# Transformer block: dilated and sliding-window attention followed by group-routed mixture of experts

A Trainium2 kernel in Tile, and a series of changes to it. Each change is traced through the code, then its result is given.

The kernel takes 256 tokens of width 1024 through normalised projections, two attention branches and a router. A loop over 32 experts of 32 slots each follows. Expert weights stream as 192 chunks through a ring of SBUF slots, six chunks per expert, loaded by DMAs on the sync queue. For each expert the tensor engine forms gate, up and down products with the 128 partitions split into four 32-row strips. A one-hot matrix `ct` then scatters the rows into four PSUM accumulators `yacc`, which also receive the residual. The last expert runs `finish_last`, which ends in the final norm and the stores, and `general` redoes tokens over capacity under `tc.If`. Tile derives the semaphores from tile accesses, and generators stepped by `run` set the order in which the code writes its instructions.

## The inputs

The reference program's inputs, by name, type and shape:

~~~text
x: float32 [1, 256, 1024]
g_mix: float32 [1, 1024]
w_in: float32 [1, 1024, 7936]
sinks: float32 [1, 16]
w_br_dil: float32 [1, 512, 1024]
w_br_swa: float32 [1, 1024, 1024]
w_out: float32 [1, 1024, 1024]
g_ffn: float32 [1, 1024]
w_group: float32 [1, 1024, 4]
b_group: float32 [1, 4]
w_router: float32 [1, 1024, 32]
b_router: float32 [1, 32]
w_e_gate: float32 [1, 32, 1024, 512]
w_e_up: float32 [1, 32, 1024, 512]
w_e_down: float32 [1, 32, 512, 1024]
g_final: float32 [1024]
~~~

## The kernel

This version passes the check below. Parts that the changes do not touch are left out, as marked.

~~~python
from contextlib import ExitStack
import numpy as np
import concourse.bass as bass
import concourse.tile as tile
from concourse import mybir
from concourse._compat import with_exitstack
F32 = mybir.dt.float32
F32R = mybir.dt.float32r
I32 = mybir.dt.int32
U32 = mybir.dt.uint32
AF = mybir.ActivationFunctionType
ALU = mybir.AluOpType
AX = mybir.AxisListType
P = 128
T = 256
D = 1024
NT = T // P
NK = D // P
EPS = 1e-6
NE = 32
NG = 4
HID = 512
CAP = 32
REP = P // CAP
DIL_UNITS = (1, 4, 16)
DIL_BACK = (128, 128, 128)
O_QD, O_KD, O_VD, O_QS, O_KS, O_VS, O_GD, O_GS = 0, 1536, 3072, 4608, 5632, 5760, 5888, 6912
BIG = 1e30
WARM = 6
def _constants():
    p = np.arange(P)[:, None]
    c = np.arange(2 * P)[None, :]
    d1 = p + P - c
    def dist(delta, unit, back, ratio):
        ok = (delta >= 0) & (delta % unit == 0) & (delta <= back * unit)
        return np.where(ok, delta * ratio, BIG)
    ratio = [2.0 ** (-8.0 * g / 3.0) for g in range(3)]
    cols = []
# ... lines 39 to 45 left out
    ident = np.eye(P)
    tri = (p < np.arange(P)[None, :]).astype(np.float64)
    count = np.tile(np.arange(1, CAP + 1)[None, :], (P, 1))
    eidx = np.tile(np.arange(NE)[None, :], (P, 1))
    gwt = np.tile(BIG * np.array([4.0, 3.0, 2.0, 1.0])[None, :], (P, 1))
    half = np.arange(P) // 64
    qd = np.stack([-0.125 / _sig_dil(2 * a + half) for a in range(4)], axis=1)
    qs = np.stack([-0.125 / _sig_swa(2 * a + half) for a in range(8)], axis=1)
    small = np.concatenate([ident, tri, count, eidx, gwt, qd, qs], axis=1)
    return small.astype(np.float32), big.astype(np.float32)
def _sig_dil(i):
    return 2.0 ** (-(i + 1) / 3.0)
def _sig_swa(h):
    return 2.0 ** (-(h + 1) / 2.0)
C_ID, C_TRI, C_CNT, C_EIX, C_GWT, C_QD, C_QS = 0, 128, 256, 288, 320, 324, 328
C_SMALL = 336
C_DIL = 768
C_BIG = 1024
@with_exitstack
def tile_hybrid_block(
    ctx: ExitStack,
    tc: tile.TileContext,
    x, g_mix, w_in, w_kvs, sinks, w_br_dil, w_br_swa, w_out, g_ffn, w_group, b_group,
    w_router, b_router, w_e_gu, w_e_down, w_e_last, g_final, c_small, c_big, out,
):
    nc = tc.nc
    x, out = x[0], out[0]
    w_group, w_router = w_group[0], w_router[0]
    sb = ctx.enter_context(tc.tile_pool(name="sb", bufs=1))
    ps = ctx.enter_context(tc.tile_pool(name="ps", bufs=1, space=bass.MemoryType.PSUM))
    V, A, PE, SP = nc.vector, nc.scalar, nc.tensor, nc.sync
    def slot(i, shape, name, dt=F32):
        return sb.tile(shape, dt, tag=f"s{i}", name=name)
    quads = ps.tile([P, 4, 512], F32, tag="quad", name="quad")
    quad = [quads[:, g, :] for g in range(4)]
    acc4 = quads.rearrange("p g (t c) -> p g t c", t=NT)
    def bank(tag, shape, name):
        return ps.tile(shape, F32, tag=tag, name=name)
    def by_class(ap):
        return ap.rearrange("p (c j) -> p c j", c=4)
    def in_order(ap):
        return ap.rearrange("p (j c) -> p c j", c=4)
    ordered = [False]
    def mm(o, lhsT, rhs, start, stop):
        i = PE.matmul(o, lhsT, rhs, start=start, stop=stop, skip_group_check=True)
        if ordered[0]:
            tc.keep_in_program_order(i)
        return i
    def turn128(o, src):
        i = PE.transpose(o, src, ident)
        if ordered[0]:
            tc.keep_in_program_order(i)
    xt = slot(0, [P, NT, D], "xt")
    cs = sb.tile([P, C_SMALL], F32, tag="cs", name="cs")
    ident = cs[:, C_ID:C_ID + P]
    grow = sb.tile([8, P], F32, tag="ct1", name="grow")
    frow = sb.tile([8, P], F32, tag="ct0", name="frow")
    SP.dma_start(xt[:, 0, :], x[0:P])
    A.dma_start(ident, c_small[:, C_ID:C_ID + P])
    SP.dma_start(xt[:, 1, :], x[P:T])
    A.dma_start(grow, g_mix[0].rearrange("(k p) -> k p", p=P))
    warm = sb.tile([P, 2], F32, tag="warm", name="warm")
    nc.gpsimd.memset(warm[:, 0:1], 1.0)
    nc.gpsimd.memset(warm[:, 1:2], EPS)
    eps = warm[:, 1:2]
    wout = sb.tile([P, 1], F32, tag="wout", name="wout")
# ... lines 112 to 115 left out
    for _ in range(WARM):
        mm(spun[:, 0:T], spin[:, 0:P], spin[:, 0:T], True, True)
    class Stream:
        def __init__(self, items):
            self.items, self.tiles, self.n, self.free = items, {}, 0, [16, 17, 18, 19]
        def load(self):
            if self.n >= len(self.items):
                return
            src, nk, ncol = self.items[self.n]
            s = self.free.pop(0)
            t = slot(s, [P, 4, 512], f"w{self.n}")
            step = 2 if self.n == 0 else nk
            for j in range(0, nk, step):
                SP.dma_start(t[:, j:j + step, :ncol], src[:, j:j + step, :])
            self.tiles[self.n] = (t, s)
            self.n += 1
    units = []
    items = []
    def unit(src, nk, ncol, kind, arg=None):
        first = len(items)
        for k0 in range(0, nk, 4):
            items.append((src[k0 // 4], 4, ncol))
        units.append(dict(first=first, nk=nk, ncol=ncol, kind=kind, arg=arg))
# ... lines 139 to 156 left out
    for _ in range(4):
        stream.load()
    SP.dma_start(cs[:, P:], c_small[:, P:])
    SP.dma_start(frow, g_ffn[0].rearrange("(k c) -> k c", c=P))
    cb = slot(9, [P, C_DIL], "cb")
    SP.dma_start(cb, c_big[:, 0:C_DIL])
    s24 = slot(24, [P, 2048], "pps")
    pps = s24[:, 0:1536].rearrange("p (i c) -> p i c", i=2)
    far = s24[:, 1536:1792]
    SP.dma_start(far, c_big[:, C_DIL:])
    sink = sb.tile([P, 16], F32, tag="sink", name="sink")
    SP.dma_start(sink, sinks[0:1, :].to_broadcast([P, 16]))
    wr = sb.tile([P, NK, NG + NE], F32, tag="ct1", name="wr")
    with nc.allow_non_contiguous_dma(reason="router weights: rows of 16 and 128 bytes, once"):
        for k2 in range(4):
            rows = slice(k2 * 256, (k2 + 1) * 256)
            SP.dma_start(wr[:, 2 * k2:2 * k2 + 2, 0:NG], w_group[rows, :].rearrange("(r p) c -> p r c", r=2))
            SP.dma_start(wr[:, 2 * k2:2 * k2 + 2, NG:], w_router[rows, :].rearrange("(r p) c -> p r c", r=2))
    rb = sb.tile([P, NG + NE], F32, tag="rb", name="rb")
    SP.dma_start(rb[:, 0:NG], b_group[0:1, :].to_broadcast([P, NG]))
    SP.dma_start(rb[:, NG:], b_router[0:1, :].to_broadcast([P, NE]))
    conv_next = [0, 0]
    wtiles = {}
    wslot = {}
    def convert(order=lambda i: i):
        u, kp = conv_next
        if u >= len(units):
            return
        un = units[u]
        n, half = un["first"] + kp // 2, kp % 2
# ... lines 187 to 215 left out
    def sm(name, shape, dt=F32):
        return sb.tile(shape, dt, tag=name, name=name)
    def rstd_of(dst, ssq):
        A.activation(dst, ssq, AF.Sqrt, scale=1.0 / D, bias=eps)
        V.reciprocal(dst, dst)
# ... lines 221 to 223 left out
    diag = sb.tile([P, 1024], F32, tag="PT", name="diag")
# ... lines 225 to 241 left out
    def turn(k):
        for t in range(NT):
            mm(hps[k][:, t * P:(t + 1) * P], xt[:, t, k * P:(k + 1) * P], diag[:, t * P:(t + 1) * P], True, True)
# ... lines 245 to 266 left out
    vst = sb.tile([P, 2, P], F32, tag="yl", name="vs")
# ... lines 268 to 272 left out
    def acc():
        bankn[0] ^= 1
        return bank(f"A{bankn[0]}", [P, 512], f"acc{acc.n}")
    acc.n = 0
    def three(o, a_hi, a_lo, b_hi, b_lo, start, stop):
        mm(o, a_hi, b_hi, start, False)
        mm(o, a_lo, b_hi, False, False)
        mm(o, a_hi, b_lo, False, stop)
    freed = []
    flip = [0]
    def copy_any(dst, src):
        flip[0] ^= 1
        if flip[0]:
            V.tensor_copy(dst, src)
        else:
            A.copy(dst, src)
    def evac(un, half, o):
# ... lines 290 to 293 left out
        elif kind == "kvs":
            vT = sb.tile([P, T], F32, tag="ct0", name="vT")
# ... lines 296 to 351 left out
        elif kind == "brs":
            if half == 0:
                mixed[arg] = (sb.tile([P, 2, 4, T], F32R, tag="PT", name="mixed0") if arg == 0
# ... lines 355 to 412 left out
    def softmax(pt_, parts, sinkcols=None):
        n = len(parts)
        nm = sb.tile([P, 4], F32, tag=f"nm{softmax.n % 2}", name=f"nm{softmax.n}")
        den = sb.tile([P, 4], F32, tag=f"den{softmax.n % 2}", name=f"den{softmax.n}")
# ... lines 417 to 427 left out
        if sinkcols is not None:
            es = sb.tile([P, 4], F32, tag="es", name=f"es{softmax.n}")
# ... lines 430 to 440 left out
    turnedp = sb.tile([P, 2, 768], F32, tag="PT", name="pT")
    more = slot(20, [P, 2048], "pT2")[:, 0:1536].rearrange("p (i c) -> p i c", i=2)
    turned4 = [turnedp[:, 0, :], turnedp[:, 1, :], more[:, 0, :], more[:, 1, :]]
    def swa_pair(a):
# ... lines 445 to 468 left out
        for b in range(2):
            r = slice(64 * b, 64 * b + 64)
            mm(o[r, 0:T], vs[0][:, 64 * kv:64 * kv + 64], pT[:, 384 * b:384 * b + T], True, False)
        for b in range(2):
            r = slice(64 * b, 64 * b + 64)
            mm(o[r, P:T], vs[1][:, 64 * kv:64 * kv + 64], pT[:, 384 * b + T:384 * b + 384], False, True)
        ys_hi, ys_lo = late["ys_hi"], late["ys_lo"]
        hi, lo, on = by_class(ys_hi[:, a, :]), by_class(ys_lo[:, a, :]), in_order(o[:, 0:T])
# ... lines 477 to 479 left out
    def dil_slot(i):
        a, b = i // 2, i % 2
        r = slice(64 * b, 64 * b + 64)
        sc = quad[2 * (i % 2):2 * (i % 2) + 2]
        for h in range(2):
            q = qa[:, b, a, h * P:(h + 1) * P]
            mm(sc[h][:, 0:T], q, ka[:, b, a, :], True, False)
            mm(sc[h][:, 0:T], q, kal[:, b, a, :], False, True)
        for h in range(2):
            for g in (1, 2):
                for cc in range(2):
                    cl = slice(P * h + 64 * cc, P * h + 64 * cc + 64)
                    mm(sc[h][64 * cc:64 * cc + 64, 192 + 64 * g:256 + 64 * g], qk[g][r, 0, a, cl], qk[g][r, 1, a, cl],
                       True, True)
        pp = pps[:, i % 2, :]
        softmax(pp, [(sc[h][:, 0:384], cb[:, 384 * h:384 * h + 384], _sig_dil(i), BIG) for h in range(2)])
# ... lines 496 to 503 left out
        if b == 0:
            return
        o = bank("V", [P, 512], f"dpv{a}")
        two = [(slice(64 * j, 64 * j + 64), slice(64 * (2 * a + j), 64 * (2 * a + j) + 64), turned4[(2 * a + j) % 4])
               for j in range(2)]
        for t in range(NT):
            for r, hc, pT in two:
                mm(o[r, 0:T], vd[t][:, 0, hc], pT[:, T * t:T * t + T], t == 0, False)
        for c in range(4):
            cl = slice(64 * c, 64 * c + 64)
            for r, hc, pT in two:
                mm(o[r, cl], vd[c // 2][:, 1 + c % 2, hc], pT[:, 2 * T + 64 * c:2 * T + 64 * c + 64], False, c == 3)
        A.copy(yd[:, 0, a, :], o[:, 0:T])
        V.tensor_tensor(out=yd[:, 1, a, :], in0=o[:, 0:T], in1=yd[:, 0, a, :].bitcast(F32), op=ALU.subtract)
        yield
    def pipelined(gens, parts):
        gens = list(gens)
        n = len(gens)
        for i in range(n + 2):
            if i < n:
                next(gens[i])
                yield
            mid = gens[i - 1] if 0 < i <= n else None
            if mid:
                next(mid)
# ... lines 529 to 532 left out
            if mid:
                for _ in range(parts - 1):
                    next(mid)
                    yield
    def interleave(main, side, ratio):
        credit = 0.0
        live = True
        for _ in main:
            credit += ratio
            while live and credit >= 1.0:
                credit -= 1.0
                live = next(side, "end") != "end"
        while live:
            live = next(side, "end") != "end"
    def steps_of(kinds):
        for u, un in enumerate(units):
            if un["kind"] in kinds:
                yield from unit_steps(u)
    chunk_items = []
    for e in range(NE):
        for k2 in range(4):
            chunk_items.append((e, 0, k2))
        for h in range(2):
            chunk_items.append((e, 1, h))
    ring = []
    chunks = {}
    nchunk = [0]
    def fill(t, e, what, i):
        if what == 0:
            SP.dma_start(t, w_e_gu[e, i].rearrange("p u r c -> p (u r c)"))
        else:
            if e == NE - 1:
                for j in range(2):
                    SP.dma_start(t[:, 1024 * j:1024 * j + 1024], w_e_last[2 * i + j].rearrange("p c j o -> p (c j o)"))
            else:
                SP.dma_start(t, w_e_down[e, i].rearrange("p c o -> p (c o)"))
    def next_slot(name):
        nchunk[0] += 1
        return slot(ring[(nchunk[0] - 1) % len(ring)], [P, 2048], name)
    def release(*slots):
        for s in slots:
            ring.append(s)
            prefetch(1)
    def prefetch(n):
        for _ in range(n):
            m = nchunk[0]
            if m >= len(chunk_items):
                return
            e, what, i = chunk_items[m]
            t = next_slot(f"ew{m}")
            fill(t, e, what, i)
            chunks[(e, what, i)] = t
    rs2 = sm("rs2", [P, 2])
    ss2 = sm("ss2", [P, 2, 4])
    gate = sm("gate", [P, NT, NE])
    asg = sm("asg", [P, NT, NE])
    pos = sm("pos", [P, NT, NE])
    rt = {}
    spare = [0]
    def room(n):
        spare[0] += n
        return late["ws"][:, 1536 + spare[0] - n:1536 + spare[0]]
    def route_piece(t, k):
        x2 = late["x2"]
        tp = bank("TV"[k % 2], [P, 512], f"xtp{t}_{k}")
        junk = sb.tile([P, T], F32, tag="yl", name=f"junk{t}_{k}")
        A.activation(junk, late["x"][:, t, T * k:T * k + T], AF.Square, accum_out=ss2[:, t, k:k + 1])
        for r in range(2):
            turn128(tp[:, r * P:(r + 1) * P], x2[:, t, 2 * k + r, :])
        if t == 0:
            xT = sb.tile([P, T], F32, tag=("ct0", "yh")[k % 2], name=f"x2T{t}_{k}")
        else:
            xT = late["ws"][:, 512 + T * k:512 + T * k + T]
        V.tensor_copy(xT, tp[:, 0:T])
        rt["x2T", t, k] = xT
    def route_logits(t, k):
        xT = rt["x2T", t, k]
        for r in range(2):
            rt["last"] = mm(quad[t][:, 0:NG + NE], xT[:, r * P:(r + 1) * P], wr[:, 2 * k + r, :],
                            k + r == 0, k + r == 4)
    def route_rstd(t):
        V.tensor_reduce(ss2[:, t, 0:1], ss2[:, t, :], axis=AX.X, op=ALU.add)
        rstd_of(rs2[:, t:t + 1], ss2[:, t, 0:1])
    def route_pick(t):
        lg = room(NG + NE)
        V.scalar_tensor_tensor(out=lg, in0=quad[t][:, 0:NG + NE], scalar=rs2[:, t:t + 1], in1=rb,
                               op0=ALU.mult, op1=ALU.add)
        gm = room(8)
# ... lines 621 to 636 left out
        eix = cs[:, C_EIX:C_EIX + NE]
        V.tensor_scalar(a1, eix, f8[:, 0:1], None, op0=ALU.is_equal)
        V.scalar_tensor_tensor(out=asg[:, t, :], in0=eix, scalar=f8[:, 1:2], in1=a1, op0=ALU.is_equal, op1=ALU.add)
        rt["pick", t] = (lg, gm, oh, t8, a1)
    def route_place(t):
        pp_ = bank(f"A{t}", [P, 512], f"pos{t}")
        if t == 0:
            mm(pp_[:, 0:NE], cs[:, C_TRI:C_TRI + P], asg[:, 0, :], True, True)
        else:
            mm(pp_[:, 0:NE], warm[:, 0:1].to_broadcast([P, P]), asg[:, 0, :], True, False)
            mm(pp_[:, 0:NE], cs[:, C_TRI:C_TRI + P], asg[:, 1, :], False, True)
        V.scalar_tensor_tensor(out=pos[:, t, :], in0=pp_[:, 0:NE], scalar=1.0, in1=asg[:, t, :], op0=ALU.add, op1=ALU.mult)
    def route_gates(t):
        lg, gm, oh, t8, a1 = rt["pick", t]
        wv = room(8)
        V.tensor_scalar(gm[:, 2:3], gm[:, 0:1], -1.0, None, op0=ALU.mult)
        tc.keep_in_program_order(
            A.activation(oh[:, 0:4], lg[:, 0:NG], AF.Exp, bias=gm[:, 2:3], accum_out=wv[:, 0:1]))
        V.tensor_tensor(out=wv[:, 1:2], in0=t8[:, 1:2], in1=t8[:, 0:1], op=ALU.subtract)
        tc.keep_in_program_order(A.activation(wv[:, 2:3], wv[:, 1:2], AF.Exp))
# ... lines 657 to 660 left out
        V.tensor_tensor(out=a2, in0=asg[:, t, :], in1=a1, op=ALU.subtract)
        V.tensor_scalar(a1, a1, wv[:, 4:5], None, op0=ALU.mult)
        V.scalar_tensor_tensor(out=gate[:, t, :], in0=a2, scalar=wv[:, 5:6], in1=a1, op0=ALU.mult, op1=ALU.add)
    for _ in steps_of(("qd", "kd", "vd")):
# ... lines 665 to 706 left out
    def count():
        cp = bank("V", [P, 512], "cnt")
        for t in range(NT):
            mm(cp[:, 0:NE], warm[:, 0:1].to_broadcast([P, P]), asg[:, t, :], t == 0, t == NT - 1)
        cmax = sm("cmax", [P, 1])
        over = sm("over", [P, 1])
        V.tensor_reduce(cmax, cp[:, 0:NE], axis=AX.X, op=ALU.max)
        V.tensor_scalar(over, cmax, float(CAP), None, op0=ALU.is_gt)
        V.tensor_copy(overi, over[0:1, :])
        V.scalar_tensor_tensor(out=gov, in0=pos, scalar=float(CAP), in1=gate, op0=ALU.is_gt, op1=ALU.mult)
    ws = [late["ws"][:, 768 * i:768 * i + 768] for i in range(2)]
    xes = sb.tile([P, 2, D], F32, tag="PT", name="xes")
# ... lines 719 to 721 left out
    def gather(e0):
# ... lines 723 to 726 left out
        def pick(t):
            eq = V.tensor_tensor(
                out=dp[:, t, :].rearrange("p (e s) -> p e s", e=REP),
                in0=cs[:, C_CNT:C_CNT + CAP].unsqueeze(1).to_broadcast([P, REP, CAP]),
                in1=pos[:, t, e0:e0 + REP].unsqueeze(2).to_broadcast([P, REP, CAP]), op=ALU.is_equal)
            if e0 <= 2 * REP:
                tc.keep_in_program_order(eq)
            V.tensor_scalar(dp[:, t, :], dp[:, t, :], rs2[:, t:t + 1], None, op0=ALU.mult)
        def products(g, hh, t):
            for j in range(4):
                kr = 4 * hh + j
                mm(g[:, j * P:(j + 1) * P], x2[:, t, kr, :], dp[:, t, :], t == 0 and j == 0, t == NT - 1)
        def normed(g, hh):
            for j in range(4):
                col = fcol[:, 4 * hh + j:4 * hh + j + 1]
                dst, src = xe[:, hh * 512 + j * P:hh * 512 + (j + 1) * P], g[:, j * P:(j + 1) * P]
                if j % 2:
                    A.activation(dst, src, AF.Copy, scale=col)
                else:
                    V.tensor_scalar(dst, src, col, None, op0=ALU.mult)
        if e0 == 0:
            for j in range(REP):
                nc.gpsimd.tensor_scalar(
                    dp[:, 0, CAP * j:CAP * j + CAP], cs[:, C_CNT:C_CNT + CAP], pos[:, 0, j:j + 1],
                    rs2[:, 0:1], op0=ALU.is_equal, op1=ALU.mult)
            gs = [bank("TV"[hh], [P, 512], f"ga0_{hh}") for hh in range(2)]
# ... lines 753 to 756 left out
            for hh in range(2):
                products(gs[hh], hh, 1)
                normed(gs[hh], hh)
            return
        for t in range(NT):
            pick(t)
# ... lines 763 to 768 left out
    def scatter_matrix(e):
        dd = ws[e % 2][:, 256:512].rearrange("p (t s) -> p t s", t=NT)
        for t in range(NT):
            eq = V.tensor_scalar(dd[:, t, :].rearrange("p (g s) -> p g s", g=REP),
                                 cs[:, C_CNT:C_CNT + CAP].unsqueeze(1).to_broadcast([P, REP, CAP]),
                                 pos[:, t, e:e + 1], None, op0=ALU.is_equal)
            if e < 2:
                tc.keep_in_program_order(eq)
        cp_ = bank("T", [P, 512], f"ct{e}")
        for t in range(NT):
            PE.transpose(cp_[:, t * P:(t + 1) * P], dd[:, t, :], ident)
        for t in range(NT):
            mm(cp_[:, T:T + 1], dd[:, t, :], gate[:, t, e:e + 1], t == 0, t == NT - 1)
        ct = sb.tile([P, T], F32R, tag=f"ct{e % 2}", name=f"cts{e}")
        gsl = sb.tile([P, 1], F32, tag=f"gsl{e % 2}", name=f"gsl{e}")
        V.tensor_copy(ct, cp_[:, 0:T])
        V.tensor_copy(gsl, cp_[:, T:T + 1])
        return ct, gsl
    def gateup(e):
        gu = bank(f"A{e % 2}", [P, 512], f"gu{e}")
        xe = xeT[e // REP]
        s0 = (e % REP) * CAP
        for k2 in range(4):
            w = chunks[(e, 0, k2)].rearrange("p (u r c) -> p u r c", u=2, r=2)
            for r in range(2):
                kr = 2 * k2 + r
                for j in range(REP):
                    mm(gu[CAP * j:CAP * j + CAP, 0:256], xe[:, kr * P + s0:kr * P + s0 + CAP],
                       w[:, :, r, P * j:P * j + P], kr == 0, kr == 7)
            if k2 == 3:
# ... lines 799 to 807 left out
    def finish(e):
        ac = acts.pop(e)
        tp = bank("T", [P, 512], f"atp{e}")
        turn128(tp[:, 0:P], ac)
        aT = ws[e % 2][:, 640:768]
        V.tensor_copy(aT, tp[:, 0:P])
        if e == NE - 1:
            busy(e, 2)
        yield
        dn = bank("V", [P, 512], f"dn{e}")
        for c in range(4):
            w = chunks[(e, 1, c // 2)].rearrange("p (c o) -> p c o", c=2)
            for g in range(REP):
                mm(dn[CAP * g:CAP * g + CAP, 0:256], aT[:, CAP * c:CAP * c + CAP],
                   w[:, c % 2, 256 * g:256 * g + 256], c == 0, c == 3)
        ct, gsl = cts.pop(e)
        y_hi = sb.tile([P, 256], F32R, tag="yh", name=f"y_hi{e}")
        y_lo = sb.tile([P, 256], F32R, tag="yl", name=f"y_lo{e}")
        A.activation(y_hi, dn[:, 0:256], AF.Copy, scale=gsl)
        y_last[:] = [y_hi]
        V.scalar_tensor_tensor(out=y_lo, in0=dn[:, 0:256], scalar=gsl, in1=y_hi.bitcast(F32),
                               op0=ALU.mult, op1=ALU.subtract)
        yield
        order = [(t, i, g) for t in range(NT) for i in range(2) for g in range(REP)]
        if e == NE - 1:
            order.sort(key=lambda a: (a[2], a[1]))
        for t, i, g in order:
            r = slice(CAP * g, CAP * g + CAP)
            mm(yacc[g][:, t, :], ct[r, t * P:(t + 1) * P], (y_hi, y_lo)[i][r, :],
               e == 0 and t == 0 and i == 0, e == NE - 1 and i == 1)
        yield
    def finish_last(e):
        ac = acts.pop(e)
        tp = bank("T", [P, 512], f"atp{e}")
        turn128(tp[:, 0:P], ac)
        aT = ws[e % 2][:, 640:768]
        V.tensor_copy(aT, tp[:, 0:P])
        busy(e, 2)
        yield
        ct, gsl = cts.pop(e)
        for g in range(REP):
            dn = bank(("V", f"A{1 - e % 2}", "T", f"A{e % 2}")[g], [P, 512], f"dn{e}_{g}")
            w = chunks[(e, 1, g // 2)][:, 1024 * (g % 2):1024 * (g % 2) + 1024].rearrange("p (c j o) -> p c j o", c=4, j=REP)
            for c in range(4):
                for j in range(REP):
                    mm(dn[CAP * j:CAP * j + CAP, 0:64], aT[:, CAP * c:CAP * c + CAP], w[:, c, j, :], c == 0, c == 3)
            y = sb.tile([P, 64], F32, tag=("yh", "yl")[g % 2], name=f"y{e}_{g}")
            pin(V.tensor_scalar(y, dn[:, 0:64], gsl, None, op0=ALU.mult))
            if g:
                gained(g - 1)
            for t in range(NT):
                for j in range(REP):
                    r = slice(CAP * j, CAP * j + CAP)
                    mm(yacc[j][:, t, 64 * g:64 * g + 64], ct[r, t * P:(t + 1) * P].bitcast(F32), y[r, :], False, True)
            for t in range(NT):
                pin(A.activation(end["tiles"][1].rearrange("p (g c) -> p g c", g=REP), quarter(t, g), AF.Square,
                                 accum_out=fs[:, t, g:g + 1]))
        gained(REP - 1)
        norm_rest()
    cts = {}
    fs = sm("fs", [P, NT, REP])
    fr = sm("fr", [P, NT])
    def norm(gf, zq, zo):
        for t in range(NT):
            for g in range(REP):
                A.activation(zq, yacc[g][:, t, :], AF.Square, accum_out=fs[:, t, g:g + 1])
                V.tensor_tensor(out=zo[:, t, g, :], in0=yacc[g][:, t, :], in1=gf[:, g, :], op=ALU.mult)
            V.tensor_reduce(fr[:, t:t + 1], fs[:, t, :], axis=AX.X, op=ALU.add)
            rstd_of(fr[:, t:t + 1], fr[:, t:t + 1])
            for h in range(2):
                z = zo[:, t, 2 * h:2 * h + 2, :]
                if h == 1:
                    A.activation(z, z, AF.Copy, scale=fr[:, t:t + 1])
                else:
                    V.tensor_scalar(z, z, fr[:, t:t + 1], None, op0=ALU.mult)
                SP.dma_start(out[t * P:(t + 1) * P, 512 * h:512 * h + 512], z.rearrange("p g c -> p (g c)"))
    end = {}
    def quarter(t, g):
        return acc4[:, :, t, 64 * g:64 * g + 64]
    def gained(g):
        gf, zq, zo = end["tiles"]
        for t in range(NT):
            c = slice(64 * g, 64 * g + 64)
            pin(V.tensor_tensor(out=zo[:, t, :, c], in0=quarter(t, g), in1=gf[:, :, c], op=ALU.mult))
    def norm_rest():
        gf, zq, zo = end["tiles"]
        pin(V.tensor_reduce(fr, fs, axis=AX.X, op=ALU.add))
        pin(A.activation(fr, fr, AF.Sqrt, scale=1.0 / D, bias=eps))
        pin(V.reciprocal(fr, fr))
        for t, k in ((0, 2), (1, 1)):
            z = zo[:, t, 0:k, :]
            pin(A.activation(z, z, AF.Copy, scale=fr[:, t:t + 1]))
            SP.dma_start(out[t * P:(t + 1) * P, 0:256 * k], z.rearrange("p g c -> p (g c)"))
            z = zo[:, t, k:, :]
            pin(V.tensor_scalar(z, z, fr[:, t:t + 1], None, op0=ALU.mult))
            SP.dma_start(out[t * P:(t + 1) * P, 256 * k:D], z.rearrange("p g c -> p (g c)"))
    def gains():
        gf, zq, zo = end["tiles"]
        for h in range(2):
            o = bank("TV"[h], [P, 512], f"gains{h}")
            for k in range(4):
                mm(o[:, k * P:(k + 1) * P], ident[0:8, 4 * h + k:4 * h + k + 1].to_broadcast([8, P]), grows, True, True)
            A.copy(gf[:, 2 * h:2 * h + 2, :], o.rearrange("p (g c) -> p g c", g=2))
    grows = late["ws"][0:8, 1536:1536 + P]
    def general(*tiles):
        rv = nc.values_load(overi[0:1, 0:1], min_val=0, max_val=1)
        tl = [chunks[k] for k in sorted(chunks) if k[0] == NE - 1]
        with tc.If(rv > 0):
            h2T, wg, wd0, wd1, misc = tl[0], tl[1], tl[2], tl[3], tl[4]
            dg = misc[:, 0:256]
            aT = misc[:, 256:1280].rearrange("p (j t) -> p j t", j=4)
            ysc = misc[:, 1280:1792]
            gc = misc[:, 1792:1794]
            sgl = misc[:, 1794:2048]
            for t in range(NT):
                V.tensor_scalar(dg[:, t * P:(t + 1) * P], ident, rs2[:, t:t + 1], None, op0=ALU.mult)
            for kr in range(8):
                o = bank("T", [P, 512], f"ov{kr}")
                for t in range(NT):
                    mm(o[:, t * P:(t + 1) * P], x2[:, t, kr, :], dg[:, t * P:(t + 1) * P], True, True)
                V.tensor_scalar(h2T[:, kr * T:(kr + 1) * T], o[:, 0:T], fcol[:, kr:kr + 1], None, op0=ALU.mult)
            wgv = wg.rearrange("p (u k r c) -> p u k r c", u=2, k=4, r=2)
            with tc.For_i(0, NE, 1) as e:
                for t in range(NT):
                    V.tensor_copy(gc[:, t:t + 1], gov[:, t, bass.ds(e, 1)])
                for i, wd in enumerate((wd0, wd1)):
                    SP.dma_start(
                        wd.rearrange("p (c o) -> p c o", c=2),
                        w_e_down[bass.ds(e, 1), i].rearrange("a p c o -> p (a c) o"))
                for j in range(4):
                    for u in range(2):
                        for k2 in range(4):
                            SP.dma_start(
                                wgv[:, u, k2],
                                w_e_gu[bass.ds(e, 1), k2, :, u, :, j * P:(j + 1) * P].rearrange(
                                    "a p r c -> p (a r) c"))
                    o = bank("T", [P, 512], f"og{j}")
                    for u in range(2):
                        for kr in range(8):
                            mm(o[:, u * T:(u + 1) * T], wgv[:, u, kr // 2, kr % 2, :], h2T[:, kr * T:(kr + 1) * T],
                               kr == 0, kr == 7)
                    A.activation(aT[:, j, :], o[:, 0:T], AF.Silu)
                    V.tensor_tensor(out=aT[:, j, :], in0=aT[:, j, :], in1=o[:, T:2 * T], op=ALU.mult)
                for t in range(NT):
                    for g in range(2):
                        o = bank("V", [P, 512], f"od{t}{g}")
                        for c in range(4):
                            wd = (wd0, wd1)[c // 2].rearrange("p (c o) -> p c o", c=2)
                            mm(o, aT[:, c, t * P:(t + 1) * P], wd[:, c % 2, 512 * g:512 * g + 512], c == 0, c == 3)
                        V.tensor_scalar(ysc, o, gc[:, t:t + 1], None, op0=ALU.mult)
                        for q in range(2):
                            mm(yacc[2 * g + q][:, t, :], ident, ysc[:, 256 * q:256 * q + 256], False, False)
            A.activation(wout, gc[:, 0:1], AF.Sqrt)
            norm(*tiles)
    def busy(e, n):
        idle = bank(f"A{1 - e % 2}", [P, 512], f"idle{busy.n}")
        busy.n += 1
        for _ in range(n):
            mm(idle[:, 0:T], y_last[0][:, 0:P], y_last[0], True, True)
    busy.n = 0
    def run(g, n=1):
        for _ in range(n):
            next(g, None)
    gat = gather(0)
    next(gat)
    route_place(1)
    next(gat, None)
    ordered[0] = False
    for t in range(NT):
        route_gates(t)
    count()
    fin = gat = iter(())
    for e in range(NE):
        if e % REP == 0 and e + REP < NE:
            gat = gather(e + REP)
        gu = gateup(e)
        run(gu)
        run(fin)
        if e == NE // 2:
            for t in range(NT):
                for g in range(REP):
                    mm(yacc[g][:, t, :], ident, late["x"][:, t, 256 * g:256 * g + 256], False, False)
        for _ in range(3):
            ordered[0] = e >= NE - 2
            if ordered[0]:
                busy(e, 3)
            run(gu)
        if e == NE - 1:
            busy(e, 2)
        prefetch(4)
        fin = (finish_last if e == NE - 1 else finish)(e)
        cts[e] = scatter_matrix(e)
        run(fin)
        run(gat)
        run(fin)
        prefetch(2)
        if e == 2:
            A.dma_start(grows, g_final.rearrange("(k p) -> k p", p=P))
        if e == NE - 3:
            gains()
        if e == NE - 4:
            gf = next_slot("gf")
            zo = next_slot("zo").rearrange("p (t g c) -> p t g c", t=NT, g=REP)
            end["tiles"] = (gf[:, 0:D].rearrange("p (g c) -> p g c", g=REP), gf[:, D:D + 256], zo)
    run(fin)
    ordered[0] = False
    general(*end["tiles"])
_INS = ["x", "g_mix", "w_in", "w_kvs", "sinks", "w_br_dil", "w_br_swa", "w_out", "g_ffn", "w_group", "b_group",
        "w_router", "b_router", "w_e_gu", "w_e_down", "w_e_last", "g_final"]
def _blocks(w):
    k, c = w.shape
    return w.reshape(k // 512, 4, P, c // 512, 512).transpose(3, 0, 2, 1, 4)
def _laid_out(inputs):
    a = {name: np.asarray(v) for name, v in inputs.items()}
    n, d = a["x"].shape[1:]
    a["x"] = a["x"].reshape(n // 4, 4, d).transpose(1, 0, 2).reshape(1, n, d)
    w = a["w_in"][0]
    a["w_in"] = _blocks(np.concatenate([w[:, :O_KS], w[:, O_GD:]], axis=1))
    a["w_kvs"] = w[:, O_KS:O_GD].reshape(1, 2, 4, P, 256).transpose(0, 1, 3, 2, 4)
    for name in ("w_br_dil", "w_br_swa", "w_out"):
        a[name] = _blocks(a[name][0])
    gu = np.stack([a["w_e_gate"][0], a["w_e_up"][0]], axis=1)
    a["w_e_gu"] = gu.reshape(NE, 2, 4, 2, P, HID).transpose(0, 2, 4, 1, 3, 5)
    a["w_e_last"] = a["w_e_down"][0, NE - 1].reshape(4, P, 4, 4, 64).transpose(3, 1, 0, 2, 4)
    a["w_e_down"] = a["w_e_down"][0].reshape(NE, 2, 2, P, D).transpose(0, 1, 3, 2, 4)
    return a
def kernel(**inputs):
    import concourse.bacc as bacc
    from concourse.bass_utils import run_bass_kernel_spmd
    nc = bacc.Bacc("TRN2", target_bir_lowering=False, num_devices=1, dynamic_dma_scratch_size=512)
    arrays, args = {}, []
    def given(name, a):
        a = np.ascontiguousarray(a)
        arrays[name] = a
        args.append(nc.dram_tensor(name, a.shape, mybir.dt.from_np(a.dtype), kind="ExternalInput").ap())
    n, d = inputs["x"].shape[1:]
    laid_out = _laid_out(inputs)
    for name in _INS:
        given(f"in_{name}_dram", laid_out[name])
    small, big = _constants()
    given("c_small_dram", small)
    given("c_big_dram", big)
    args.append(nc.dram_tensor("out_0_dram", inputs["x"].shape, F32, kind="ExternalOutput").ap())
    with tile.TileContext(nc) as tc:
        tile_hybrid_block(tc, *args)
    r = run_bass_kernel_spmd(nc, [arrays], core_ids=[0])
    return np.ascontiguousarray(
        r.results[0]["out_0_dram"].reshape(4, n // 4, d).transpose(1, 0, 2)).reshape(1, n, d)
~~~

## The check

Each version is built for the chip and then run in the instruction-level simulator with its race detector on. The run must end, and the outputs must be finite and agree with the reference within bounds. A version can fail by a data race (a PSUM bank conflict among them), a semaphore race, a deadlock, NaN or inf, wrong values, a read of memory that it has not written, or a refusal by the build. The simulator fills memory that was never written with NaN and refuses most reads of bytes that still belong to an earlier tile. Tile gives a tile its slot at its first write; tiles of one tag take their slots in the order in which the code first writes them, while other ready work may be reordered; a deadlock over slots is found when the kernel is built.

## Change 1, to the kernel above

~~~diff
--- before.py
+++ after.py
@@ -76,9 +76,7 @@
     V, A, PE, SP = nc.vector, nc.scalar, nc.tensor, nc.sync
     def slot(i, shape, name, dt=F32):
         return sb.tile(shape, dt, tag=f"s{i}", name=name)
-    quads = ps.tile([P, 4, 512], F32, tag="quad", name="quad")
-    quad = [quads[:, g, :] for g in range(4)]
-    acc4 = quads.rearrange("p g (t c) -> p g t c", t=NT)
+    quad = [ps.tile([P, 512], F32, tag=f"quad{g}", name=f"quad{g}") for g in range(4)]
     def bank(tag, shape, name):
         return ps.tile(shape, F32, tag=tag, name=name)
     def by_class(ap):
@@ -563,7 +561,7 @@
         else:
             if e == NE - 1:
                 for j in range(2):
-                    SP.dma_start(t[:, 1024 * j:1024 * j + 1024], w_e_last[2 * i + j].rearrange("p c j o -> p (c j o)"))
+                    SP.dma_start(t[:, 1024 * j:1024 * j + 1024], w_e_last[2 * i + j].rearrange("p c o -> p (c o)"))
             else:
                 SP.dma_start(t, w_e_down[e, i].rearrange("p c o -> p (c o)"))
     def next_slot(name):
@@ -847,23 +845,15 @@
         ct, gsl = cts.pop(e)
         for g in range(REP):
             dn = bank(("V", f"A{1 - e % 2}", "T", f"A{e % 2}")[g], [P, 512], f"dn{e}_{g}")
-            w = chunks[(e, 1, g // 2)][:, 1024 * (g % 2):1024 * (g % 2) + 1024].rearrange("p (c j o) -> p c j o", c=4, j=REP)
+            w = chunks[(e, 1, g // 2)][:, 1024 * (g % 2):1024 * (g % 2) + 1024].rearrange("p (c o) -> p c o", c=4)
             for c in range(4):
-                for j in range(REP):
-                    mm(dn[CAP * j:CAP * j + CAP, 0:64], aT[:, CAP * c:CAP * c + CAP], w[:, c, j, :], c == 0, c == 3)
-            y = sb.tile([P, 64], F32, tag=("yh", "yl")[g % 2], name=f"y{e}_{g}")
-            pin(V.tensor_scalar(y, dn[:, 0:64], gsl, None, op0=ALU.mult))
-            if g:
-                gained(g - 1)
+                mm(dn[CAP * c:CAP * c + CAP, 0:256], aT[:, CAP * c:CAP * c + CAP], w[:, c, :], True, True)
+            y = sb.tile([P, 256], F32, tag=("yh", "yl")[g % 2], name=f"y{e}_{g}")
+            pin(V.tensor_scalar(y[:, 0:P], dn[:, 0:P], gsl, None, op0=ALU.mult))
+            pin(A.activation(y[:, P:2 * P], dn[:, P:2 * P], AF.Copy, scale=gsl))
             for t in range(NT):
-                for j in range(REP):
-                    r = slice(CAP * j, CAP * j + CAP)
-                    mm(yacc[j][:, t, 64 * g:64 * g + 64], ct[r, t * P:(t + 1) * P].bitcast(F32), y[r, :], False, True)
-            for t in range(NT):
-                pin(A.activation(end["tiles"][1].rearrange("p (g c) -> p g c", g=REP), quarter(t, g), AF.Square,
-                                 accum_out=fs[:, t, g:g + 1]))
-        gained(REP - 1)
-        norm_rest()
+                mm(yacc[g][:, t, :], ct[:, t * P:(t + 1) * P].bitcast(F32), y, False, True)
+            norm_quarter(g)
     cts = {}
     fs = sm("fs", [P, NT, REP])
     fr = sm("fr", [P, NT])
@@ -882,15 +872,13 @@
                     V.tensor_scalar(z, z, fr[:, t:t + 1], None, op0=ALU.mult)
                 SP.dma_start(out[t * P:(t + 1) * P, 512 * h:512 * h + 512], z.rearrange("p g c -> p (g c)"))
     end = {}
-    def quarter(t, g):
-        return acc4[:, :, t, 64 * g:64 * g + 64]
-    def gained(g):
+    def norm_quarter(g):
         gf, zq, zo = end["tiles"]
         for t in range(NT):
-            c = slice(64 * g, 64 * g + 64)
-            pin(V.tensor_tensor(out=zo[:, t, :, c], in0=quarter(t, g), in1=gf[:, :, c], op=ALU.mult))
-    def norm_rest():
-        gf, zq, zo = end["tiles"]
+            pin(A.activation(zq, yacc[g][:, t, :], AF.Square, accum_out=fs[:, t, g:g + 1]))
+            pin(V.tensor_tensor(out=zo[:, t, g, :], in0=yacc[g][:, t, :], in1=gf[:, g, :], op=ALU.mult))
+        if g < REP - 1:
+            return
         pin(V.tensor_reduce(fr, fs, axis=AX.X, op=ALU.add))
         pin(A.activation(fr, fr, AF.Sqrt, scale=1.0 / D, bias=eps))
         pin(V.reciprocal(fr, fr))
@@ -995,6 +983,8 @@
         if e == NE - 1:
             busy(e, 2)
         prefetch(4)
+        if e == NE - 1:
+            gains()
         fin = (finish_last if e == NE - 1 else finish)(e)
         cts[e] = scatter_matrix(e)
         run(fin)
@@ -1003,9 +993,7 @@
         prefetch(2)
         if e == 2:
             A.dma_start(grows, g_final.rearrange("(k p) -> k p", p=P))
-        if e == NE - 3:
-            gains()
-        if e == NE - 4:
+        if e == NE - 2:
             gf = next_slot("gf")
             zo = next_slot("zo").rearrange("p (t g c) -> p t g c", t=NT, g=REP)
             end["tiles"] = (gf[:, 0:D].rearrange("p (g c) -> p g c", g=REP), gf[:, D:D + 256], zo)
@@ -1028,7 +1016,7 @@
         a[name] = _blocks(a[name][0])
     gu = np.stack([a["w_e_gate"][0], a["w_e_up"][0]], axis=1)
     a["w_e_gu"] = gu.reshape(NE, 2, 4, 2, P, HID).transpose(0, 2, 4, 1, 3, 5)
-    a["w_e_last"] = a["w_e_down"][0, NE - 1].reshape(4, P, 4, 4, 64).transpose(3, 1, 0, 2, 4)
+    a["w_e_last"] = a["w_e_down"][0, NE - 1].reshape(4, P, 4, 256).transpose(2, 1, 0, 3)
     a["w_e_down"] = a["w_e_down"][0].reshape(NE, 2, 2, P, D).transpose(0, 1, 3, 2, 4)
     return a
 def kernel(**inputs):
~~~

The four accumulators become separate PSUM tiles, the last expert's down projection and final norm go by 256-column quarters, and gf and zo are claimed at NE - 2 with gains() run at NE - 1. Two things are to be checked: whether ct over all 128 partitions sums the four strips of dn exactly once, and whether the ring slots taken by gf and zo hold no chunk still unread.

`scatter_matrix` compares one 32-value count, broadcast over `REP`, with `pos`, so rows 32c + s of `ct` are four copies of one slot row, and `gsl` repeats each slot's gate in the same way. `w_e_last` is now ordered [g, p, c, o], so `w[:, c, :]` is hidden block c of output quarter g. Strip c of `dn` is that block's partial product, in its own 32-partition quadrant, so the four `True, True` matmuls clear nothing of each other. The 128-row matmul with `ct` adds rows s, 32 + s, 64 + s and 96 + s: each partial once.

There are 32 × 6 = 192 chunks. `release` prefetches one chunk per slot and each expert prefetches six, so L slots give L + 174 numbered chunks after expert 28. The removed claim at `NE - 4` skips no chunk only if L is at least 18, and the kernel above passes, so it is. At `NE - 2` all 192 are numbered, and `gf` and `zo` displace chunks 192 - L and 193 - L, at most 175. Those belong to expert 29 or earlier and are read; expert 31 holds 186 to 191. `gains()` writes `gf` before `norm_quarter` reads it.

Verdict: it passes the check.

Result: the version passed the check.

## Change 2, on top of change 1

~~~diff
--- before.py
+++ after.py
@@ -559,11 +559,12 @@
         if what == 0:
             SP.dma_start(t, w_e_gu[e, i].rearrange("p u r c -> p (u r c)"))
         else:
-            if e == NE - 1:
-                for j in range(2):
-                    SP.dma_start(t[:, 1024 * j:1024 * j + 1024], w_e_last[2 * i + j].rearrange("p c o -> p (c o)"))
-            else:
-                SP.dma_start(t, w_e_down[e, i].rearrange("p c o -> p (c o)"))
+            parts = 2 if (e, i) == (NE - 1, 1) else 1
+            n = 2 // parts
+            for j in range(parts):
+                SP.dma_start(
+                    t[:, 1024 * n * j:1024 * n * (j + 1)],
+                    w_e_down[e, i, :, n * j:n * (j + 1), :].rearrange("p c o -> p (c o)"))
     def next_slot(name):
         nchunk[0] += 1
         return slot(ring[(nchunk[0] - 1) % len(ring)], [P, 2048], name)
~~~

The last expert's down weights are loaded from w_e_down instead of w_e_last, with chunk (NE - 1, 1) split into two DMAs. Two things are to be checked: whether the two DMAs together fill all 2048 columns of t with the intended rows of w_e_down, and whether the order fill gives the last expert's chunks is the order in which finish_last reads w.

`w_e_down` is laid out as [e, i, p, c, o] with two c and 1024 o. For chunk (31, 0), `parts` is 1 and `n` is 2, so one DMA writes columns 0 to 2047. For chunk (31, 1), `parts` is 2 and `n` is 1, so two DMAs write columns 0 to 1023 and 1024 to 2047. Every column of `t` is written once, and column 1024c + o of chunk i holds down-weight row 128(2i + c) + p, output column o.

`finish_last` takes `chunks[(e, 1, g // 2)]`, the half at `1024 * (g % 2)`, and views it as `"p (c o) -> p c o"` with `c=4`. It needs row 128c + p, output column 256g + o. The half now holds row 128g + p, output column 256c + o: hidden block and output quarter have changed places. They agree only where c equals g.

Strip c of `dn` therefore multiplies the activations of block c by the weights of block g, and `ct` sums four different output quarters into `yacc[g]`. All values stay finite, but expert 31's contribution is wrong for the tokens in its slots.

Verdict: it gives wrong values.

Result: the version gave wrong values.

~~~text
output 0 (1, 256, 1024): relative error 6.298e-02 (under 2e-2 is asked for); farthest at (0, 77, 128): -0.4960295557975769 for 0.9347521066665649
~~~

## Change 3, on top of change 1

~~~diff
--- before.py
+++ after.py
@@ -847,12 +847,15 @@
             dn = bank(("V", f"A{1 - e % 2}", "T", f"A{e % 2}")[g], [P, 512], f"dn{e}_{g}")
             w = chunks[(e, 1, g // 2)][:, 1024 * (g % 2):1024 * (g % 2) + 1024].rearrange("p (c o) -> p c o", c=4)
             for c in range(4):
-                mm(dn[CAP * c:CAP * c + CAP, 0:256], aT[:, CAP * c:CAP * c + CAP], w[:, c, :], True, True)
-            y = sb.tile([P, 256], F32, tag=("yh", "yl")[g % 2], name=f"y{e}_{g}")
-            pin(V.tensor_scalar(y[:, 0:P], dn[:, 0:P], gsl, None, op0=ALU.mult))
-            pin(A.activation(y[:, P:2 * P], dn[:, P:2 * P], AF.Copy, scale=gsl))
+                for j in range(REP):
+                    mm(dn[CAP * j:CAP * j + CAP, 0:64], aT[:, CAP * c:CAP * c + CAP],
+                       w[:, c, 64 * j:64 * j + 64], c == 0, c == 3)
+            y = sb.tile([P, 64], F32, tag=("yh", "yl")[g % 2], name=f"y{e}_{g}")
+            pin(V.tensor_scalar(y, dn[:, 0:64], gsl, None, op0=ALU.mult))
             for t in range(NT):
-                mm(yacc[g][:, t, :], ct[:, t * P:(t + 1) * P].bitcast(F32), y, False, True)
+                for j in range(REP):
+                    r = slice(CAP * j, CAP * j + CAP)
+                    mm(yacc[g][:, t, 64 * j:64 * j + 64], ct[r, t * P:(t + 1) * P].bitcast(F32), y[r, :], False, True)
             norm_quarter(g)
     cts = {}
     fs = sm("fs", [P, NT, REP])
~~~

In finish_last, each strip of dn now accumulates 64 columns over all four c, and each row strip of ct and y feeds its own 64 columns of yacc[g]. Two things are to be checked: whether strip j of dn holds the full sum for columns 64j onward of quarter g, and whether matmuls from four row strips may write the one PSUM bank of yacc[g] in succession.

For each c, the inner loop writes `dn[CAP * j:CAP * j + CAP, 0:64]` from `w[:, c, 64 * j:64 * j + 64]`, with start at c == 0 and stop at c == 3. Each strip is one 32-partition quadrant, so the four starts clear separate regions. The stationary slice of `aT` spans all 128 partitions. Strip j thus holds the full sum over four hidden blocks for columns 64j onward of quarter g.

The scatter uses `ct[r, t * P:(t + 1) * P]` as stationary operand. For g = 0 and t = 0, j = 0 starts at partition 0 and j = 1 at partition 32: two row tiles of the array. Both write all 128 partitions of `yacc[0]`, one 512-value bank, at columns 0 to 63 and 64 to 127.

The PSUM page of the Trainium skill says different row tiles may not access one bank at the same time, disjoint columns included, and leaves the synchronisation to software. In `finish`, bank g receives strip g alone; here consecutive matmuls from different strips collide in the bank of `yacc[0]`, which a chip would also report.

Verdict: it fails with a data race.

Result: the version failed with a data race.

~~~text
PsumBankConflict: PSUM bank conflict (core 0): PE WRITE(quad0_61) and the earlier PE WRITE(quad0_61) both use PSUM bank 0, partitions 0-31, and nothing orders them: the earlier instruction is PE instruction #4486 and engine PE is only synchronized with PE instructions through #4485. PSUM collision: two Tensor Engine matmuls from different row tiles (stationary operands at SBUF partitions 0 and 32, tiling mode 32x128) write the same PSUM bank quadrant (partitions 0-127 and 0-127) without ordering. The PE array runs different row tiles of one tiling mode concurrently; on trn2 this is NRT error 1004 (PSUM_COLLISION) at 4 or more fp32 columns per matmul and silently wrong sums at 1-2 columns. Order the two with a semaphore wait, or put them on different banks. (neuron-cc's scheduler fences such pairs, in a pass concourse does not run; Tile serializes the accesses to each PSUM bank.)
[cut]
~~~

## Change 4, to the kernel above

~~~diff
--- before.py
+++ after.py
@@ -561,11 +561,12 @@
         if what == 0:
             SP.dma_start(t, w_e_gu[e, i].rearrange("p u r c -> p (u r c)"))
         else:
-            if e == NE - 1:
-                for j in range(2):
-                    SP.dma_start(t[:, 1024 * j:1024 * j + 1024], w_e_last[2 * i + j].rearrange("p c j o -> p (c j o)"))
-            else:
-                SP.dma_start(t, w_e_down[e, i].rearrange("p c o -> p (c o)"))
+            parts = 2 if (e, i) == (NE - 1, 1) else 1
+            n = 2 // parts
+            for j in range(parts):
+                SP.dma_start(
+                    t[:, 1024 * n * j:1024 * n * (j + 1)],
+                    w_e_down[e, i, :, n * j:n * (j + 1), :].rearrange("p c o -> p (c o)"))
     def next_slot(name):
         nchunk[0] += 1
         return slot(ring[(nchunk[0] - 1) % len(ring)], [P, 2048], name)
~~~

For the last expert, fill now reads w_e_down in place of w_e_last, using two DMAs for chunk (NE - 1, 1) and one for chunk (NE - 1, 0). Two things are to be checked: whether finish_last's "p (c j o)" view of each 1024-column half matches what fill puts there, and whether the DMAs of each chunk cover all of t without overlap.

`w_e_last` comes from `.reshape(4, P, 4, 4, 64).transpose(3, 1, 0, 2, 4)`, so the view `"p (c j o) -> p c j o"` in `finish_last` expects `w[:, c, j, :]` to hold down-weight row 128c + p, output column 256j + 64g + o. `fill` now copies `w_e_down`, whose chunk i holds row 128(2i + c) + p at column 1024c + o. The half for g, in chunk `g // 2` at `1024 * (g % 2)`, therefore holds row 128g + p, output column 256c + 64j + o. The two agree only where c and j both equal g, one of sixteen blocks.

For the coverage, chunk (31, 0) has `parts` 1 and `n` 2, one DMA over columns 0 to 2047. Chunk (31, 1) has `parts` 2 and `n` 1, over columns 0 to 1023 and 1024 to 2047. Nothing overlaps or stays unwritten, so every value is finite.

The four matmuls over c in each strip of `dn` pair activations of block c with weights of block g, and the scatter adds those sums to `yacc[j]`. Tokens routed to expert 31 get wrong outputs.

Verdict: it gives wrong values.

Result: the version gave wrong values.

~~~text
output 0 (1, 256, 1024): relative error 7.046e-02 (under 2e-2 is asked for); farthest at (0, 77, 128): -0.4854181110858917 for 0.9347521066665649
~~~
